# A change to a kernel

A Trainium2 kernel in raw Bass. Each change is traced through the code before it is run; then its result is given, and at the end why.

## The inputs

From the reference program:

~~~python
D_MODEL = 1024
BATCH = 1
SEQ = 512
DEPTH = 2
DEC_BATCH = 1
DEC_SEQ = 64
PAST_LEN = 512
CHUNK = 64
PLE_DIM = 256
HEAD_DIM = 64
NORM_EPS = 1e-6
NEG_BIG = -1e30
TINY = 1e-30
Q_BLOCK = 128
D_FF = 2816
MLA_HEADS = 6
MLA_Q_LORA = 256
MLA_KV_LORA = 128
MLA_NOPE = 64
MLA_ROPE = 32
MLA_V = 64
ROPE_BASE = 10000.0
SWA_HEADS = 6
SWA_KV_HEADS = 2
SWA_WINDOW = 128
SWA_WIN_CHUNKS = SWA_WINDOW // CHUNK
HG_HEADS = 4
HG_KEY = 64
HG_VAL = 64
MLA_IN = MLA_Q_LORA + MLA_KV_LORA + MLA_ROPE
SWA_IN = (SWA_HEADS + 2 * SWA_KV_HEADS) * HEAD_DIM
HG_IN = HG_HEADS * (2 * HG_KEY + 2 * HG_VAL)
D_IN = MLA_IN + SWA_IN + HG_IN
D_MIX = MLA_HEADS * MLA_V + SWA_HEADS * HEAD_DIM + HG_HEADS * HG_VAL
kernel_name = 'hybrid_mla_swa_hgrn2_streaming_step'
_drawn_inputs = setup_inputs
def setup_inputs(seed: int = 0) -> dict:
    key = jax.random.key(seed)
    ks = jax.random.split(key, 40)
    it = iter([ks[j] for j in range(40)])
    nrm = lambda shape, scale: jax.random.normal(next(it), shape, jnp.float32) * scale
    gain = lambda shape: 1.0 + 0.05 * jax.random.normal(next(it), shape, jnp.float32)
    return {
        'x_prompt': nrm((BATCH, SEQ, D_MODEL), 1.0),
        'x_sample': nrm((DEC_BATCH, DEC_SEQ, D_MODEL), 1.0),
        'p_prompt': nrm((DEPTH, BATCH, SEQ, PLE_DIM), 1.0),
        'p_sample': nrm((DEPTH, DEC_BATCH, DEC_SEQ, PLE_DIM), 1.0),
        'cache_mla_ckv': nrm((DEPTH, DEC_BATCH, PAST_LEN, MLA_KV_LORA), 1.0),
        'cache_mla_krope': nrm((DEPTH, DEC_BATCH, PAST_LEN, MLA_ROPE), 1.0),
        'cache_swa_k': nrm((DEPTH, DEC_BATCH, SWA_WINDOW, SWA_KV_HEADS, HEAD_DIM), 1.0),
        'cache_swa_v': nrm((DEPTH, DEC_BATCH, SWA_WINDOW, SWA_KV_HEADS, HEAD_DIM), 1.0),
        'state_hgrn': nrm((DEPTH, DEC_BATCH, HG_HEADS, HG_KEY, HG_VAL), 0.5),
        'ffn1_norm': gain((DEPTH, D_MODEL)),
        'ffn1_up': nrm((DEPTH, D_MODEL, 2 * D_FF), D_MODEL ** -0.5),
        'ffn1_down': nrm((DEPTH, D_FF, D_MODEL), D_FF ** -0.5),
        'mix_norm': gain((DEPTH, D_MODEL)),
        'w_in': nrm((DEPTH, D_MODEL, D_IN), D_MODEL ** -0.5),
        'mla_q_norm': gain((DEPTH, MLA_Q_LORA)),
        'mla_w_uq': nrm((DEPTH, MLA_Q_LORA, MLA_HEADS * (MLA_NOPE + MLA_ROPE)), MLA_Q_LORA ** -0.5),
        'mla_kv_norm': gain((DEPTH, MLA_KV_LORA)),
        'mla_w_ukv': nrm((DEPTH, MLA_KV_LORA, MLA_HEADS * (MLA_NOPE + MLA_V)), MLA_KV_LORA ** -0.5),
        'swa_sinks': nrm((DEPTH, SWA_HEADS), 0.5),
        'hg_lb_logits': nrm((DEPTH, HG_HEADS * HG_KEY), 0.5),
        'hg_out_norm': gain((DEPTH, HG_VAL)),
        'w_out': nrm((DEPTH, D_MIX, D_MODEL), D_MIX ** -0.5),
        'ffn2_norm': gain((DEPTH, D_MODEL)),
        'ffn2_up': nrm((DEPTH, D_MODEL, 2 * D_FF), D_MODEL ** -0.5),
        'ffn2_down': nrm((DEPTH, D_FF, D_MODEL), D_FF ** -0.5),
        'ple_norm': gain((DEPTH, D_MODEL)),
        'ple_gate': nrm((DEPTH, D_MODEL, D_MODEL), D_MODEL ** -0.5),
        'ple_proj': nrm((DEPTH, PLE_DIM, D_MODEL), PLE_DIM ** -0.5),
        'final_norm': gain((D_MODEL,)),
    }
def setup_inputs(seed=0):
    import zlib
    import numpy as np
    out = dict(_drawn_inputs(seed))
    spreads = {}
    factors = {'mla_q_norm': 8.0, 'swa_sinks': 8.0, 'hg_out_norm': 3.408, 'ple_norm': 4.861}
    for name, (base, spread) in spreads.items():
        noise = np.random.default_rng([zlib.crc32(name.encode()), seed]).standard_normal(out[name].shape)
        drawn = base * np.exp(spread * noise) if base else spread * noise
        out[name] = __import__('jax').numpy.asarray(drawn.astype(out[name].dtype))
    for name, factor in factors.items():
        out[name] = (out[name] * factor).astype(out[name].dtype)
    return out
~~~

## The kernel

This version passes the check below. Parts that the changes do not touch are left out, as marked.

~~~python
from contextlib import ExitStack
import numpy as np
import concourse.bass as bass
from concourse import mybir
F32 = mybir.dt.float32
F32R = mybir.dt.float32r
U8 = mybir.dt.uint8
ALU = mybir.AluOpType
ACT = mybir.ActivationFunctionType
AX = mybir.AxisListType
P = 128
DEPTH, D_MODEL, D_FF = 2, 1024, 2816
PROMPT, SAMPLE, PAST = 512, 64, 512
TOK = PROMPT + SAMPLE
HALF = TOK // 2
KD = D_MODEL // P
# ... lines 17 to 29 left out
BLOCKS = ((0, 128), (128, 128), (256, 128), (384, 128), (512, 64))
# ... lines 31 to 43 left out
def plan():
# ... lines 45 to 47 left out
    def chunk(name, *made):
# ... lines 49 to 51 left out
        last_use.append(len(uses) - 1)
    def ffn(f):
        for g, pairs in enumerate(FF_GROUPS):
# ... lines 55 to 61 left out
    for name in W_IN:
        if name == "spare":
            chunks[name] = len(chunks)
            last_use.append(len(uses) - 1)
# ... lines 66 to 71 left out
        if name == "swk":
            use("kr.sum")
# ... lines 74 to 85 left out
    assert len(chunks) % W_SLOTS == 0
    return chunks, uses, last_use
CH, US, LAST = plan()
N_CH = len(CH)
# ... lines 90 to 101 stand in the diff
        return (128, 256, 256, 256, 192)[v]
    return (128, 256, 384, 512, PAST + SAMPLE)[v]
def unit_tiles(u):
    kind, _, v = unit(u)
    if kind == "swa":
# ... lines 107 to 113 stand in the diff
        if u == MEAN_SQUARES + 3:
            for j in range(2):
                uses["M", j] = len(uses)
        if opens_mla_pair(u):
            for piece in PIECES:
                uses[piece, unit(u)[1]] = len(uses)
        uses["s", u] = len(uses)
    return uses
# ... lines 122 to 129 stand in the diff
    def __init__(self, ctx, nc, name, per, seed=0):
        self.sem = ctx.enter_context(nc.semaphore(name))
        self.per, self.seed = per, seed
    def at(self, layer, count, more=0):
        return layer * self.per + (count + self.seed) + more
def hybrid_step(nc, x_t, p_t, w_all, uq, ukv, par_d, logits_d, cos_sin, ident_d, ones_d, head_ones_d, comb_d,
# ... lines 136 to 138 left out
    with ctx:
        base = -(-nc.sbuf_base // 64) * 64
        top = [base]
        def place(name, shape, dt=F32, at=None):
            size = int(np.prod(shape[1:])) * (1 if dt == U8 else 4)
            offset = top[0] if at is None else at
            if at is None:
                top[0] += -(-size // 32) * 32
            return nc.alloc_sbuf_tensor_at(name, shape, dt, offset=offset)
        T_BYTES = TOK * 4
        h = place("h", [P, KD, TOK])
        region = [top[0], top[0] + 2 * KD * T_BYTES]
        top[0] += 4 * KD * T_BYTES
# ... lines 152 to 174 left out
        dense_at = top[0]
        G = place("G", [P, 2, TOK])
        hk = place("hk", [P, 2, TOK])
        hq = place("hq", [P, 2, TOK])
# ... lines 179 to 191 stand in the diff
        swq = place("swq", [P, 3, TOK])
        swk = place("swk", [P, PROMPT + 128 + SAMPLE])
        swv = place("swv", [P, 6, P])
        cq = place("cq", [P, 2, TOK])
        ckv = place("ckv", [P, PROMPT + PAST + SAMPLE])
# ... lines 197 to 199 left out
        def arena(i):
            m = Arena()
            xg_at, hid_at = region[i], region[1 - i]
            hid_lo_at = hid_at + KD * T_BYTES
            m.xg_hi = place(f"xg_hi_{i}", [P, KD, TOK], F32R, at=xg_at)
# ... lines 205 to 210 stand in the diff
            m.kr = place(f"kr_{i}", [P, TOK], at=hid_at + T_BYTES)
            m.c_root = place(f"c_root_{i}", [P, TOK], at=hid_at + 2 * T_BYTES)
            m.A = place(f"A_{i}", [P, 2, N_HG, 64], at=hid_at + 3 * T_BYTES)
            m.swvT = place(f"swvT_{i}", [P, TOK], at=hid_at + 5 * T_BYTES)
            m.eG = place(f"eG_{i}", [P, 2, TOK], at=hid_at + 6 * T_BYTES)
            m.lv_q = m.eG
            m.qG = place(f"qG_{i}", [P, 2, TOK], at=hid_lo_at)
            m.fx = place(f"fx_{i}", [P, 2, TOK], at=hid_lo_at + 2 * T_BYTES)
            m.lv_e = place(f"lv_e_{i}", [P, 2, TOK], at=hid_lo_at + 2 * T_BYTES)
            m.vT = place(f"vT_{i}", [P, 2, TOK], at=hid_lo_at + 4 * T_BYTES)
            m.kdT = place(f"kdT_{i}", [P, 2, N_HG, 64], at=hid_lo_at + 4 * T_BYTES)
            m.kd = place(f"kd_{i}", [P, 2, TOK], at=hid_lo_at + 6 * T_BYTES)
# ... lines 223 to 225 left out
            def over(name, shape):
                t = place(name, shape, at=off[0])
                off[0] += -(-int(np.prod(shape[1:])) * 4 // 32) * 32
                assert off[0] <= xg_at + 2 * KD * T_BYTES
                return t
            m.kT = over(f"kT_{i}", [P, 2, PROMPT + PAST + SAMPLE])
            m.qT = over(f"qT_{i}", [P, 2, TOK])
            m.prob = over(f"prob_{i}", [P, 2, 2, 512])
            m.probT = over(f"probT_{i}", [P, 2, 2, 512])
# ... lines 235 to 239 left out
        sq8 = place("sq8", [P, KD, TOK], at=region[1] + KD * T_BYTES)
        ps = ctx.enter_context(nc.psum_tensor("ps", [P, 8, 512], F32))
        SUM_SLOT = US["gate5"]
        def slot(u):
            return ps[:, bank(u):bank(u) + 2, 0:HALF]
# ... lines 245 to 248 left out
        def hg_bank(name):
            return 6 - 2 * (STEPS.index(name) % 2)
        def hg_flat(name):
            b0 = hg_bank(name)
            return ps[:, b0:b0 + 2, :].rearrange("p a n -> p (a n)")
        def hg_chunks(b0, first, count):
            at = 64 * (first - 4 if first >= 4 else first)
            bank_no = b0 + (1 if first >= 4 else 0)
            return ps[:, bank_no, at:at + 64 * count]
# ... lines 258 to 261 left out
        def ev(name, per, seed=0):
            return Event(ctx, nc, name, per, seed)
# ... lines 264 to 330 left out
        scored = ev("scored", UNITS)
        bound_done = ev("bound_done", UNITS)
        exp_done = ev("exp_done", UNITS // 2)
        recip_done = ev("recip_done", UNITS)
        id_ready = ev("id_ready", UNITS)
# ... lines 336 to 343 stand in the diff
        sig_done = ev("sig_done", 8)
        emb_mul = ev("emb_mul", 8)
        h_emb = ev("h_emb", 8)
# ... lines 347 to 358 stand in the diff
            engine.wait_ge(s_free[x % 2].sem, s_free[x % 2].at(layer, 2 * (x // 2 + 1)))
        def made_wait(engine, layer, x):
            engine.wait_ge(s_made[x % 2].sem, s_made[x % 2].at(layer, x // 2 + 1))
        def s_pair(x):
            return ps[:, 2 * (x % 2):2 * (x % 2) + 2, :]
        def s_flat(x):
            return s_pair(x).rearrange("p a n -> p (a n)")
        def by_itself(engine):
            engine.sem_inc(passed.sem, 1)
        UP = [(f, g, pairs) for f in ("ffn1", "ffn2") for g, pairs in enumerate(FF_GROUPS)]
        def hid_before(f, g):
            return sum(FF_GROUPS[:g]) + (22 if f == "ffn2" else 0)
        @block.sync
        def _(sp):
# ... lines 373 to 382 left out
            for dst, src in ((ones[:, :], ones_d), (cs[:, :], cos_sin), (ident[:, :], ident_d),
                             (head_ones[:, :], head_ones_d), (comb[:, :, :], comb_d), (dist[:, :], dist_d),
                             (mask_f[:, :, :], mask_d), (diag[:, :], diag_d), (lbl[:, :, :], logits_d)):
                sp.dma_start(dst, src).then_inc(const_in.sem, 16)
            for L, m in enumerate(arenas):
# ... lines 388 to 392 left out
                sp.dma_start(ckv[:, PROMPT:PROMPT + PAST], ckv_c[L]).then_inc(layer_in.sem, 16)
                sp.dma_start(swk[:, PROMPT:PROMPT + 128], swk_c[L]).then_inc(layer_in.sem, 16)
# ... lines 395 to 400 left out
                for a in range(2):
                    sp.dma_start(m.kT[64:96, a, PROMPT:PROMPT + PAST], krope_c[L]).then_inc(late_in.sem, 16)
# ... lines 403 to 406 left out
                sp.dma_start(ckv_o[L, :, 0:PROMPT], ckv[:, 0:PROMPT]).then_inc(stored.sem, 16)
                sp.dma_start(ckv_o[L, :, PROMPT:TOK], ckv[:, PROMPT + PAST:]).then_inc(stored.sem, 16)
                sp.dma_start(krope_o[L], krs[64:96, :]).then_inc(stored.sem, 16)
                sp.wait_ge(drained.sem, drained.at(L, US["swq2"] + 1))
                sp.dma_start(swk_o[L, 0], swk[:, PROMPT - 128:PROMPT]).then_inc(stored.sem, 16)
                sp.dma_start(swk_o[L, 1], swk[:, PROMPT + 64:]).then_inc(stored.sem, 16)
# ... lines 413 to 427 left out
        def _(act):
# ... lines 429 to 432 left out
            def split_hi(layer, n, more=0):
# ... lines 434 to 438 left out
                act.activation(w_hi[:, s, :], w_raw[:, n % RAW_SLOTS, :], ACT.Copy).then_inc(whi_ready.sem, 1)
# ... lines 440 to 448 left out
            def xg_split(t, gain, to):
                act.activation(to.xg_hi[:, t, :], h[:, t, :], ACT.Copy, scale=par[:, gain + t:gain + t + 1]) \
# ... lines 451 to 501 left out
            def mixer_inputs(L):
                for name in W_IN:
# ... lines 504 to 536 left out
                    if name in TAIL:
                        for n in levels_beside(TAIL.index(name) + 1):
                            exponent(L, n)
            def to_head_rows(dst, j, name):
                src = hg_flat(name)
                for a in range(2):
                    rows = slice(64 * a, 64 * a + 64)
                    for half in range(2):
                        act.activation(dst[rows, j, half:8:2, :],
                                       src[64 * half:64 * half + 64, 0:512]
                                       .rearrange("p (b k) -> p b k", b=4)[:, :, 64 * a:64 * a + 64], ACT.Copy)
                    ins = act.activation(dst[rows, j, 8, :], src[0:64, 512 + 64 * a:512 + 64 * a + 64], ACT.Copy)
                return ins
            def exponent(L, n):
                j, lv = divmod(n, LEVELS)
# ... lines 552 to 554 left out
            def head_out(L, j):
                act.wait_ge(O_made.sem, O_made.at(L, j + 1))
                for first, count in ((0, 4), (4, 5)):
                    ins = act.activation(hk[:, j, 64 * first:64 * (first + count)],
                                         hg_chunks(hg_bank(f"H{j}"), first, count), ACT.Copy, scale=0.125)
                ins.then_inc(O_out.sem, 2)
            def project(L, pr):
                act_k, act_n, act_e, act_c, act_v = (X[i, pr] for i in "KNECV")
                values = mv[pr % 2]
                made_wait(act, L, act_k)
                act.activation(m.kT[0:64, 1, 0:1024], s_flat(act_k)[64:P, :], ACT.Copy) \
                   .then_inc(s_free[act_k % 2].sem, 1)
                made_wait(act, L, act_n)
                act.activation(halves(m.qT[0:64, 1, :]), s_pair(act_n)[64:P, :, 0:HALF], ACT.Copy) \
                   .then_inc(s_free[act_n % 2].sem, 1)
                made_wait(act, L, act_e)
                for a in range(2):
                    act.activation(m.kT[0:64, a, 1024:], s_pair(act_e)[64 * a:64 * a + 64, 0, 0:64], ACT.Copy)
                act.activation(values[0:64, 8, :], s_pair(act_e)[0:64, 1, 0:P], ACT.Copy) \
                   .then_inc(s_free[act_e % 2].sem, 2)
                made_wait(act, L, act_c)
                act.activation(halves(m.qT[64:96, 1, :]), s_pair(act_c)[96:P, :, 0:HALF], ACT.Copy) \
                   .then_inc(s_free[act_c % 2].sem, 1)
                made_wait(act, L, act_v)
                act.activation(values[:, 0:8, :].rearrange("p (a t) v -> p a (t v)", a=2), s_pair(act_v), ACT.Copy) \
                   .then_inc(s_free[act_v % 2].sem, 2)
            def softmax_exp(L, u):
                kind, pr, v = unit(u)
# ... lines 583 to 587 left out
                for a in range(1 if v == 4 else 2):
                    if kind == "swa":
# ... lines 590 to 592 left out
                        if a or v == 4:
                            ins.then_inc(exp_done.sem, 1)
# ... lines 595 to 601 left out
            def copy_t(L, u):
                v, n = unit(u)[2], len(unit_tiles(u))
                act.wait_ge(turned.sem, turned.at(L, u + 1))
                if u >= 2:
                    act.wait_ge(pv_done.sem, pv_done.at(L, u - 1))
                if v == 4:
                    act.activation(m.probT[0:64, u % 2, 1, 0:P], ps[0:64, 7, 0:P], ACT.Copy)
                    act.activation(m.probT[:, u % 2, 0, 0:P * (n - 1)], ps[:, 6, 0:P * (n - 1)], ACT.Copy) \
                       .then_inc(probT_ready.sem, 1)
# ... lines 611 to 620 stand in the diff
                copy_t(L, 0)
                head_out(L, 1)
                softmax_exp(L, 2)
                for u in range(UNITS):
                    if u + 1 < UNITS:
                        copy_t(L, u + 1)
                    if u == MEAN_SQUARES:
                        for j in range(2):
                            x = X["M", j]
                            made_wait(act, L, x)
                            act.activation(halves(m.tmp[:, j, :]), s_pair(x)[:, :, 0:HALF], ACT.Sqrt,
                                           bias=eps[:, 0:1]).then_inc(s_free[x % 2].sem, 2)
                    if opens_mla_pair(u + 3):
# ... lines 634 to 650 stand in the diff
                    limits()
                mixer_inputs(L)
                attention(L)
                for t in range(KD):
# ... lines 655 to 657 left out
                act.activation(p_hi[:, :, :], p_raw[:, :, :], ACT.Copy).then_inc(p_split.sem, 1)
# ... lines 659 to 678 left out
            for c, cols in enumerate(token_half):
                act.wait_ge(last_gate.sem, c + 1)
                act.activation(gate[:, 1, cols], gate[:, 1, cols], ACT.Sigmoid).then_inc(last_sig.sem, 1)
            for c, cols in enumerate(token_half):
                act.wait_ge(last_sum.sem, c + 1)
                act.activation(r[:, cols], slot(SUM_SLOT)[:, c, :], ACT.Sqrt, bias=eps[:, 0:1]) \
                   .then_inc(last_root.sem, 1)
        @block.vector
        def _(dve):
# ... lines 688 to 691 left out
            def split_lo(layer, n, more=0):
                s = n % W_SLOTS
                dve.wait_ge(whi_ready.sem, whi_ready.at(layer, n + 1, more * 4))
                dve.tensor_tensor(w_lo[:, s, :], w_raw[:, n % RAW_SLOTS, :], w_hi[:, s, :].bitcast(F32),
                                  ALU.subtract).then_inc(wlo_ready.sem, 1)
# ... lines 697 to 712 left out
            def xg_rest(layer, t, count, gain, to):
                dve.wait_ge(xhi_ready.sem, count)
                dve.scalar_tensor_tensor(to.xg_lo[:, t, :], h[:, t, :], par[:, gain + t:gain + t + 1],
                                         to.xg_hi[:, t, :].bitcast(F32), ALU.mult, ALU.subtract) \
# ... lines 717 to 734 left out
            def limits():
# ... lines 736 to 739 left out
                dve.tensor_tensor(lbt[:, 1, :], lbl[:, 0, :], lbt[:, 0, :], ALU.subtract).then_inc(lb_step.sem, 1)
                dve.tensor_tensor(lbt[:, 2, :], lbl[:, 1, :], lbt[:, 0, :], ALU.subtract).then_inc(lb_step.sem, 1)
# ... lines 742 to 751 left out
                dve.tensor_tensor(lb_next[:, :], lbt[:, 2, :], lbt[:, 1, :], ALU.subtract).then_inc(lb_step.sem, 1)
# ... lines 753 to 819 left out
            def decays(L):
# ... lines 821 to 828 left out
                dve.tensor_tensor(blocks64(m.kd[:, :, :].rearrange("p j n -> p (j n)")),
                                  g[:, :, HG_CHUNK - 1:HG_CHUNK].to_broadcast([P, 2 * N_HG, HG_CHUNK]), g,
                                  ALU.subtract).then_inc(kd_diff.sem, 1)
# ... lines 832 to 838 left out
            def mixer_inputs(L):
                for name in W_IN:
# ... lines 841 to 880 left out
                    elif name == "swk":
# ... lines 882 to 887 left out
                        dve.wait_ge(made.sem, made.at(L, US["kr.sum"] + 1))
# ... lines 889 to 902 left out
            def to_parts(L, u, dst, sample_at):
# ... lines 904 to 907 left out
                dve.tensor_tensor(dst[:, sample_at:sample_at + SAMPLE], ps[:, bank(u) + 1, PROMPT - HALF:HALF],
                                  r[:, PROMPT:], ALU.mult).then_inc(drained.sem, 1)
            def turned_values(L):
# ... lines 911 to 913 left out
                dve.tensor_copy(swv[0:64, 5, :], ps[0:64, bank(u) + 1, 0:P]).then_inc(drained.sem, 1)
# ... lines 915 to 946 left out
            def products(L, n):
# ... lines 948 to 951 left out
                def part(ap, second):
                    cut = slice(w // 2, w) if second else slice(0, w // 2)
# ... lines 954 to 958 left out
                dve.tensor_tensor(part(m.lv_q[:, n % 2, :], True), part(hq[:, j, :], True), part(e, True),
                                  ALU.mult).then_inc(lv_qk.sem, 1)
                dve.tensor_tensor(part(m.lv_k[:, n % 2, :], False), part(hk[:, j, :], False), part(e, False),
                                  ALU.mult).then_inc(lv_qk.sem, 1)
            def take(L, n):
                j, lv = divmod(n, LEVELS)
# ... lines 965 to 969 left out
                for first, count in ((0, 4), (4, 5)):
                    src, dst = blocks64(hg_chunks(b0, first, count)), m.A[:, j, first:first + count, :]
                    if lv == 0:
                        ins = dve.tensor_tensor(dst, src, diag[:, :].unsqueeze(1).to_broadcast([P, count, HG_CHUNK]),
                                                ALU.mult)
                    else:
                        ins = dve.copy_predicated(dst, mask[:, lv - 1, :].unsqueeze(1)
                                                  .to_broadcast([P, count, HG_CHUNK]), src)
                ins.then_inc(A_taken.sem, 1)
            def head_norm(L, u):
                flat = lambda t: t.rearrange("p a n -> p (a n)")
                if u in HEAD_NORM[0:2]:
                    j = HEAD_NORM.index(u)
                    slot_wait(dve, L, X["M", j])
                    dve.reciprocal(m.tmp[:, j, :], m.tmp[:, j, :]).then_inc(O_norm.sem, 1)
                if u == HEAD_NORM[2]:
# ... lines 986 to 989 left out
                if u == HEAD_NORM[3]:
                    dve.wait_ge(O_norm.sem, O_norm.at(L, 3))
                    dve.tensor_tensor(hk[:, :, :], hk[:, :, :], hg[:, :, :], ALU.mult).then_inc(O_norm.sem, 1)
                if u == HEAD_HI + 1:
                    dve.wait_ge(O_hi.sem, O_hi.at(L, 1))
                    dve.tensor_tensor(m.hid_lo[:, 6:8, :], hk[:, :, :], m.hid_hi[:, 6:8, :].bitcast(F32),
                                      ALU.subtract).then_inc(O_lo.sem, 1)
# ... lines 997 to 1009 left out
            def bias(L, u):
                _, pr, v = unit(u)
                b, x, nk = u % 2, X["s", u], unit_keys(u)
                made_wait(dve, L, x)
                for a in range(2):
                    rows = slice(64 * a, 64 * a + 64) if v == 4 else slice(0, P)
                    at = 0 if v == 4 else a
                    hd = pr + 3 * a
                    if v == 4:
                        k0 = 64 * a
                        dve.tensor_copy(score[rows, b, 0, nk:nk + 1], sink8[rows, hd:hd + 1])
# ... lines 1021 to 1025 left out
                    dve.scalar_tensor_tensor(score[rows, b, at, 0:nk], dist[rows, k0:k0 + nk],
                                             -slope / SWA_SCALE, s_pair(x)[rows, a, 0:nk],
                                             ALU.mult, ALU.add).then_inc(s_free[x % 2].sem, 1)
            def bound(L, u):
                kind, _, v = unit(u)
                b, x, nk = u % 2, X["s", u], unit_keys(u)
                n = 1 if v == 4 else 2
                if kind == "swa":
                    slot_wait(dve, L, x)
                    src = score[:, b, 0, 0:nk + 1] if v == 4 else score[:, b, :, 0:nk + 1]
                else:
                    made_wait(dve, L, x)
                    src = s_flat(x)[:, 0:nk] if v == 4 else s_pair(x)[:, :, 0:nk]
                dve.reduce_max(m.stat[:, b, 0:n], src, AX.X).then_inc(scored.sem, 1)
                dve.wait_ge(scored.sem, scored.at(L, u + 1))
                dve.tensor_scalar(m.stat[:, b, 2:2 + n], m.stat[:, b, 0:n], -SWA_SCALE if kind == "swa" else -MLA_SCALE,
                                  None, ALU.mult).then_inc(bound_done.sem, 1)
            def invert(L, u):
                b, n = u % 2, 1 if unit(u)[2] == 4 else 2
                exp_wait(dve, L, u)
# ... lines 1046 to 1057 stand in the diff
                    bias(L, u)
                    bound(L, u)
                invert(L, 0)
                bias(L, 2)
                invert(L, 1)
                bound(L, 2)
                for u in range(UNITS):
                    if opens_mla_pair(u + 3):
                        project(L, unit(u + 3)[1])
                    if u + 3 < UNITS and unit(u + 3)[0] == "swa":
                        bias(L, u + 3)
                    if u + 2 < UNITS:
# ... lines 1070 to 1080 stand in the diff
                    limits()
                mixer_inputs(L)
                attention(L)
                for t in range(KD):
                    step(L, CH[f"out{t}"])
# ... lines 1086 to 1093 left out
                dve.tensor_tensor(p_lo[:, :, :], p_raw[:, :, :], p_hi[:, :, :].bitcast(F32), ALU.subtract) \
# ... lines 1095 to 1124 left out
            for c, cols in enumerate(token_half):
                dve.tensor_tensor(gate[:, 1, cols], slot(u)[:, c, :], r[:, cols], ALU.mult).then_inc(last_gate.sem, 1)
            for c, cols in enumerate(token_half):
                dve.wait_ge(last_sig.sem, c + 1)
                dve.tensor_tensor(val[:, 1, cols], gate[:, 1, cols], pp[:, t % 4, cols], ALU.mult) \
                   .then_inc(last_mul.sem, 1)
                dve.wait_ge(last_mul.sem, c + 1)
                dve.tensor_tensor(h[:, t, cols], h[:, t, cols], val[:, 1, cols], ALU.add).then_inc(last_h.sem, 1)
                dve.wait_ge(last_h.sem, c + 1)
                dve.tensor_tensor(val[:, 0, cols], h[:, t, cols], h[:, t, cols], ALU.mult).then_inc(last_sq.sem, 1)
            for c, cols in enumerate(token_half):
                dve.wait_ge(last_root.sem, c + 1)
                dve.reciprocal(r[:, cols], r[:, cols]).then_inc(last_inv.sem, 1)
                dve.wait_ge(last_inv.sem, c + 1)
                for t in range(KD):
                    dve.scalar_tensor_tensor(m.y[:, t, cols], h[:, t, cols],
                                             par[:, PAR["next"] + t:PAR["next"] + t + 1],
                                             r[:, cols], ALU.mult, ALU.mult).then_inc(y_done.sem, 1)
        @block.gpsimd
        def _(pool):
# ... lines 1145 to 1159 left out
            def scale_identity(L, u):
                b, n = u % 2, 1 if unit(u)[2] == 4 else 2
# ... lines 1162 to 1171 left out
            for L, m in enumerate(arenas):
# ... lines 1173 to 1196 left out
        def _(pe):
# ... lines 1198 to 1231 left out
            def ffn(L, f):
                set_no = 0 if f == "ffn1" else 2
                for g, pairs in enumerate(FF_GROUPS):
# ... lines 1235 to 1252 left out
                    with pe.Fori(0, KD // 4) as i:
                        for q in range(4):
# ... lines 1255 to 1257 left out
                            dense(d0 + q, v0 + q, m.hid_hi, m.hid_lo, tuple(range(pairs)), wait=wait) \
# ... lines 1259 to 1304 left out
            def hgrn(L, name):
                kind, n = name[0], int(name[1:])
# ... lines 1307 to 1315 left out
                if kind == "D":
                    pe.wait_ge(kdT_ready.sem, kdT_ready.at(L, n + 1))
                    by_itself(pe)
                    by_half(L, 9 * n, lambda a, rows, c: state_parts(n, b0, rows, c)).then_inc(dS_made.sem, 1)
# ... lines 1320 to 1326 left out
                if kind == "H":
                    pe.wait_ge(A_taken.sem, A_taken.at(L, LEVELS * (n + 1)))
                    by_itself(pe)
                    by_half(L, 9 * n + 8, lambda a, rows, c: heads(n, b0, rows, c)).then_inc(O_made.sem, 1)
# ... lines 1331 to 1344 left out
            def half_count(at):
                order = [9 * int(x[1:]) if x[0] == "D" else 9 * int(x[1:]) + 8 if x[0] == "H" else
# ... lines 1347 to 1370 left out
            def heads(j, b0, rows, c):
                out = hg_out(b0, rows, c)
                ins = pe.matmul(out, V[rows, j, c, :], m.A[rows, j, c, :], start=True, stop=(c == 0))
                if c:
                    state = S[rows, j, c - 1 if c < N_HG - 1 else S_SAMPLE, :]
                    ins = pe.matmul(out, state, m.qG[rows, j, 64 * c:64 * c + 64], start=False, stop=True)
                return ins
            def mean_squares(L):
                pe.wait_ge(O_sq.sem, O_sq.at(L, 1))
                for j in range(2):
                    x = X["M", j]
                    b0 = take_slot(L, x)
                    for c in range(2):
                        ins = pe.matmul(ps[:, b0 + c, 0:HALF], head_ones[:, :],
# ... lines 1385 to 1389 left out
            def project(L, pr):
# ... lines 1391 to 1394 left out
                def query(x, cols):
                    b0 = take_slot(L, x)
                    for k in range(2):
                        for c in range(2):
                            ins = pe.matmul(ps[:, b0 + c, 0:HALF], uq_w[:, k, pr, cols],
                                            cq[:, k, c * HALF:(c + 1) * HALF], start=(k == 0), stop=(k == 1))
                    ins.then_inc(s_made[x % 2].sem, 1)
                query(X["R", pr], slice(0, P))
                x = X["K", pr]
                b0 = take_slot(L, x)
                for c in range(2):
                    ins = pe.matmul(ps[:, b0 + c, :], wk, ckv[:, 512 * c:512 * c + 512], start=True, stop=True)
                ins.then_inc(s_made[x % 2].sem, 1)
                query(X["N", pr], slice(P, 2 * P))
                x = X["E", pr]
                b0 = take_slot(L, x)
                pe.matmul(ps[:, b0, 0:64], wk, ckv[:, 1024:], start=True, stop=True)
                pe.matmul(ps[0:64, b0 + 1, 0:P], ckv[:, 1024:], wv, start=True, stop=True) \
# ... lines 1413 to 1415 left out
                for c in range(2):
                    ins = pe.matmul(ps[:, b0 + c, 0:HALF], comb[:, 1, :], m.tq[:, c * HALF:(c + 1) * HALF],
# ... lines 1418 to 1421 left out
                for t in range(8):
                    ins = pe.matmul(ps[:, b0 + t // 4, 128 * (t % 4):128 * (t % 4) + 128],
                                    ckv[:, 128 * t:128 * t + 128], wv, start=True, stop=True)
                ins.then_inc(s_made[x % 2].sem, 1)
            def scores(L, u):
                kind, pr, v = unit(u)
                x, nk = X["s", u], unit_keys(u)
                t0, nq = BLOCKS[v]
                b0 = take_slot(L, x)
                by_itself(pe)
                for a in range(2):
                    if kind == "swa":
                        rows = slice(64 * a, 64 * a + 64)
                        k0 = (0, 0, 128, 256, 512)[v]
                        q, keys = swq[rows, pr, t0:t0 + nq], swk[rows, k0:k0 + nk]
                        to = slice(64 * a, 64 * a + 64) if v == 4 else slice(0, P)
                        ins = pe.matmul(ps[to, b0 + a, 0:nk], q, keys, start=True, stop=True)
                        continue
                    q = m.qT[0:100, a, t0:t0 + nq]
                    if v < 4:
                        ins = pe.matmul(ps[:, b0 + a, 0:nk], q, m.kT[0:100, a, 0:nk], start=True, stop=True)
                        continue
                    to = slice(64 * a, 64 * a + 64)
                    pe.matmul(ps[to, b0, 0:512], q, m.kT[0:100, a, PROMPT:PROMPT + 512], start=True, stop=True)
                    ins = pe.matmul(ps[to, b0 + 1, 0:nk - 512], q, m.kT[0:100, a, PROMPT + 512:PROMPT + nk],
                                    start=True, stop=True)
                ins.then_inc(s_made[x % 2].sem, 1)
            def turn(L, u):
                v, tiles = unit(u)[2], unit_tiles(u)
# ... lines 1451 to 1455 left out
                for i in range(len(tiles)):
                    if v == 4:
                        last = i == len(tiles) - 1
                        kn = 64 if last else P
                        to = ps[0:64, 7, 0:P] if last else ps[:, 6, P * i:P * i + P]
                        ins = pe.matmul(to, flat[:, P * i:P * i + kn], m.scaled_id[:, u % 2, 0, :], start=True, stop=True)
                        continue
                    for a in range(2):
                        ins = pe.matmul(ps[:, 6 + a, P * i:P * i + P], m.prob[:, u % 2, a, P * i:P * i + P],
                                        m.scaled_id[:, u % 2, a, :], start=True, stop=True)
                ins.then_inc(turned.sem, 1)
            def weigh(L, u):
                kind, pr, v = unit(u)
# ... lines 1469 to 1476 stand in the diff
                    last = i == len(tiles) - 1
                    kn = 64 if v == 4 and last else P
                    for a in range(2):
                        rows = slice(64 * a, 64 * a + 64)
                        values = (swv if kind == "swa" else mv[pr % 2])[0:kn, t, rows]
                        if v == 4:
                            src = m.probT[0:kn, u % 2, 1 if last else 0, (0 if last else P * i) + 64 * a:
# ... lines 1484 to 1490 stand in the diff
                scores(L, 2)
                turn(L, 0)
                for u in range(UNITS):
                    opens = opens_mla_pair(u + 3) or u == MEAN_SQUARES
                    if opens and u + 1 < UNITS:
                        turn(L, u + 1)
                    if u == MEAN_SQUARES:
                        mean_squares(L)
                    if opens_mla_pair(u + 3):
                        project(L, unit(u + 3)[1])
                    if u + 3 < UNITS:
                        scores(L, u + 3)
                    if not opens and u + 1 < UNITS:
                        turn(L, u + 1)
                    weigh(L, u)
            for L, m in enumerate(arenas):
                ffn(L, "ffn1")
                mixer_inputs(L)
                attention(L)
                mixed = (3, 4, 5, 6, 7, 0, 1, 2)
# ... lines 1511 to 1520 stand in the diff
                          wait=split if t == 0 else None).then_inc(made.sem, 1)
                ffn(L, "ffn2")
                pe.wait_ge(p_ready.sem, p_ready.at(L, 1))
                for half in range(2):
# ... lines 1525 to 1540 left out
            for c, cols in enumerate(token_half):
                pe.matmul(ps[:, b0 + c, 0:HALF], ones[:, :], acc[:, cols], start=True, stop=False)
            for c, cols in enumerate(token_half):
                pe.wait_ge(last_sq.sem, c + 1)
                pe.matmul(ps[:, b0 + c, 0:HALF], ones[:, :], val[:, 0, cols], start=False, stop=True) \
# ... lines 1546 to 1548 left out
def _weights(a):
    out = np.zeros((DEPTH * N_CH, P, CHUNK_W), np.float32)
    for i in range(DEPTH):
        def put(name, block):
            out[i * N_CH + CH[name], :, :block.shape[1]] = block
        for f in ("ffn1", "ffn2"):
            up, down = a[f + "_up"][i], a[f + "_down"][i]
            j = 0
            for g, pairs in enumerate(FF_GROUPS):
# ... lines 1558 to 1564 left out
        mla, swa, hgr = 0, 416, 1056
        kr = w[:, mla + 384:mla + 416]
        swapped = np.concatenate([kr[:, 16:], kr[:, :16]], axis=1)
        cols = {"ckv": w[:, 256:384], "kr": np.concatenate([kr, swapped, kr, swapped], axis=1),
                "swk": w[:, swa + 384:swa + 512], "swv": w[:, swa + 512:swa + 640]}
        for j in range(2):
            cols[f"cq{j}"] = w[:, P * j:P * (j + 1)]
            for s, name in enumerate("qfig"):
                cols[f"{name}{j}"] = w[:, hgr + 256 * s + P * j:hgr + 256 * s + P * (j + 1)]
        for j in range(3):
            cols[f"swq{j}"] = np.concatenate([w[:, swa + 64 * hd:swa + 64 * hd + 64] for hd in (j, j + 3)], axis=1)
        for name, c in cols.items():
            put(name, _chunk(c))
        order = list(range(384))
        for j in range(3):
            for hd in (j, j + 3):
                order += list(range(384 + 64 * hd, 384 + 64 * hd + 64))
        order += list(range(768, 1024))
        wo = a["w_out"][i][order]
# ... lines 1584 to 1592 left out
def _constants():
# ... lines 1594 to 1600 left out
    for i in range(ROPE):
        for a, first, to in ((0, 0, 64), (1, 0, 64), (1, 64, 96)):
            comb[first + i, a, to + i] = comb[first + 32 + i, a, to + i] = 1
# ... lines 1604 to 1641 left out
        for pr in range(3):
# ... lines 1643 to 1682 left out
~~~

## The check

Each version is built for the chip and then run in the instruction-level simulator with its race detector on. The run must end, and the outputs must be finite and agree with the reference within bounds. A version can fail by a data race, a semaphore race, a deadlock, NaN or inf, wrong values, a read of memory that it has not written, or a refusal by the build. The simulator fills memory that was never written with NaN and refuses most reads of bytes that still belong to an earlier tile.

## Change 1, to the kernel above

~~~diff
--- before.py
+++ after.py
@@ -90,12 +90,34 @@
 PAD_US = -len(US) % 4
 N_US = len(US) + PAD_US
 PAIRS, VARIANTS = 6, 5
-MEAN_SQUARES, HEAD_NORM, HEAD_HI = 17, (18, 19, 21, 22), 23
+MEAN_SQUARES, HEAD_NORM, HEAD_HI = 11, (12, 13, 15, 16), 17
 UNITS = PAIRS * VARIANTS
 PIECES = ("R", "K", "N", "E", "C", "V")
+BANDED_FIRST = 4
+N_KIND = UNITS // 2
+def order():
+    units = [("swa", i) for i in range(BANDED_FIRST)]
+    for i in range(N_KIND):
+        units.append(("mla", i))
+        if BANDED_FIRST + i < N_KIND:
+            units.append(("swa", BANDED_FIRST + i))
+    return units
+ORDER = order()
 def unit(u):
-    pair, v = divmod(u, VARIANTS)
-    return ("swa" if pair < 3 else "mla"), pair % 3, v
+    kind, i = ORDER[u]
+    return kind, i // VARIANTS, i % VARIANTS
+def banded_no(u):
+    return ORDER[u][1]
+def in_small_bank(u):
+    return unit(u)[0] == "swa" or unit(u)[2] == 4
+def small_bank_no(u):
+    return sum(in_small_bank(x) for x in range(u))
+def finishes(u):
+    kind, pair, v = unit(u)
+    if kind == "swa":
+        return ("swa", pair, 0) if v == 4 else None
+    return ("mla", pair, v - 3) if v >= 3 else None
+FINISHED = [finishes(u) for u in range(UNITS) if finishes(u)]
 def unit_keys(u):
     kind, _, v = unit(u)
     if kind == "swa":
@@ -107,7 +129,7 @@
         return ((0,), (0, 1), (1, 2), (2, 3), (4, 5))[v]
     return ((0,), (0, 1), (0, 1, 2), (0, 1, 2, 3), (4, 5, 6, 7, 8))[v]
 def opens_mla_pair(u):
-    return u < UNITS and u % VARIANTS == 0 and unit(u)[0] == "mla"
+    return u < UNITS and unit(u)[0] == "mla" and unit(u)[2] == 0
 def score_uses():
     uses = {}
     for u in range(UNITS):
@@ -122,8 +144,8 @@
 X = score_uses()
 S_USES = len(X) // 2
 assert len(X) % 2 == 0
-def out_tile(pair):
-    return (pair + 3) % 6
+def out_tile(kind, pair):
+    return pair + (3 if kind == "swa" else 0)
 class Arena:
     pass
 class Event:
@@ -179,13 +201,13 @@
         hg = place("hg", [P, 2, TOK])
         gate = place("gate", [P, 2, TOK], at=dense_at)
         val = place("val", [P, 2, TOK], at=dense_at + 2 * T_BYTES)
-        mv = [place(f"mv{i}", [P, 9, P], at=dense_at + 4 * (1 - i) * T_BYTES) for i in range(2)]
         score = place("score", [P, 2, 2, 257], at=dense_at)
         p_hi = place("p_hi", [P, 2, TOK], F32R, at=dense_at + 4 * T_BYTES)
         p_lo = place("p_lo", [P, 2, TOK], F32R, at=dense_at + 6 * T_BYTES)
         v_at = top[0]
         V = place("V", [P, 2, N_HG, 64])
         S = place("S", [P, 2, N_HG + 2, 64])
+        mv = [place(f"mv{i}", [P, 9, P], at=at) for i, at in enumerate((dense_at + 4 * T_BYTES, v_at))]
         pp = place("pp", [P, 4, TOK], at=v_at)
         mask_f = place("mask_f", [P, LEVELS - 1, HG_CHUNK], at=v_at)
         e_end = place("e_end", [P, 2, N_HG])
@@ -205,6 +227,7 @@
             m.xg_lo = place(f"xg_lo_{i}", [P, KD, TOK], F32R, at=xg_at + KD * T_BYTES)
             m.hid_hi = place(f"hid_hi_{i}", [P, KD, TOK], F32R, at=hid_at)
             m.hid_lo = place(f"hid_lo_{i}", [P, KD, TOK], F32R, at=hid_lo_at)
+            m.out_raw = place(f"out_raw_{i}", [P, KD, TOK], at=hid_lo_at)
             m.tmp = place(f"tmp_{i}", [P, 2, TOK], at=hid_lo_at + 6 * T_BYTES)
             m.tq = place(f"tq_{i}", [P, TOK], at=hid_at + 2 * T_BYTES)
             m.cq1_sq = place(f"cq1_sq_{i}", [P, TOK], at=hid_at)
@@ -336,8 +359,9 @@
         turned = ev("turned", UNITS)
         probT_ready = ev("probT_ready", UNITS)
         pv_done = ev("pv_done", UNITS)
-        att_hi = ev("att_hi", 2 * PAIRS)
-        att_lo = ev("att_lo", 2 * PAIRS)
+        att_hi = ev("att_hi", len(FINISHED))
+        att_lo = ev("att_lo", len(FINISHED))
+        out_copied = ev("out_copied", N_KIND + 3)
         sample_half = ev("sample_half", 3)
         p_split = ev("p_split", 1)
         p_ready = ev("p_ready", 1)
@@ -347,12 +371,18 @@
         y_done = ev("y_done", 0)
         token_half = (slice(0, HALF), slice(HALF, TOK))
         stored = ev("stored", 16 * 10)
-        out_cols = (slice(0, PROMPT), slice(PROMPT, TOK))
-        out_flat = ps[:, 4:6, :].rearrange("p a n -> p (a n)")[:, 0:TOK]
+        def out_cols(done):
+            kind, _, part = done
+            return slice(0, TOK) if kind == "swa" else (slice(0, PROMPT), slice(PROMPT, TOK))[part]
+        def out_source(m, done):
+            kind, pair, part = done
+            if kind == "mla" and part == 0:
+                return ps[:, 4, :]
+            return m.out_raw[:, out_tile(kind, pair), out_cols(done)]
         block = ctx.enter_context(nc.Block())
         def exp_wait(engine, layer, u):
             if unit(u)[0] == "swa":
-                engine.wait_ge(exp_done.sem, exp_done.at(layer, u + 1))
+                engine.wait_ge(exp_done.sem, exp_done.at(layer, banded_no(u) + 1))
             else:
                 slot_wait(engine, layer, X["s", u])
         def slot_wait(engine, layer, x):
@@ -611,10 +641,20 @@
                 else:
                     act.activation(m.probT[:, u % 2, :, 0:P * n], ps[:, 6:8, 0:P * n], ACT.Copy) \
                        .then_inc(probT_ready.sem, 1)
-            def outputs(L, pair, part):
-                cols = out_cols[part]
-                act.wait_ge(pv_done.sem, pv_done.at(L, VARIANTS * pair + 4 + part))
-                act.activation(m.hid_hi[:, out_tile(pair), cols], out_flat[:, cols], ACT.Copy).then_inc(att_hi.sem, 1)
+            def copy_out(L, u):
+                kind, pair, v = unit(u)
+                t0, nq = BLOCKS[v]
+                act.wait_ge(pv_done.sem, pv_done.at(L, u + 1))
+                act.activation(m.out_raw[:, out_tile(kind, pair), t0:t0 + nq], ps[:, 5, 0:nq], ACT.Copy) \
+                   .then_inc(out_copied.sem, 1)
+            def outputs(L, u):
+                done = finishes(u)
+                if in_small_bank(u):
+                    act.wait_ge(out_copied.sem, out_copied.at(L, small_bank_no(u) + 1))
+                else:
+                    act.wait_ge(pv_done.sem, pv_done.at(L, u + 1))
+                act.activation(m.hid_hi[:, out_tile(*done[0:2]), out_cols(done)], out_source(m, done), ACT.Copy) \
+                   .then_inc(att_hi.sem, 1)
             def attention(L):
                 softmax_exp(L, 0)
                 softmax_exp(L, 1)
@@ -634,17 +674,17 @@
                         project(L, unit(u + 3)[1])
                     if u + 3 < UNITS:
                         softmax_exp(L, u + 3)
-                    if u % VARIANTS == 4:
-                        outputs(L, u // VARIANTS, 0)
-                    if u and u % VARIANTS == 0:
-                        outputs(L, u // VARIANTS - 1, 1)
+                    if u and finishes(u - 1):
+                        outputs(L, u - 1)
+                    if in_small_bank(u):
+                        copy_out(L, u)
                     if u == 0:
                         act.wait_ge(O_out.sem, O_out.at(L, 4))
                         act.activation(m.tmp[:, 0:2, :], hk[:, :, :], ACT.Square).then_inc(O_sq.sem, 1)
                     if u == HEAD_HI:
                         act.wait_ge(O_norm.sem, O_norm.at(L, 4))
                         act.activation(m.hid_hi[:, 6:8, :], hk[:, :, :], ACT.Copy).then_inc(O_hi.sem, 1)
-                outputs(L, PAIRS - 1, 1)
+                outputs(L, UNITS - 1)
             for L, m in enumerate(arenas):
                 ffn(L, "ffn1")
                 if L == 0:
@@ -1046,12 +1086,12 @@
                 if u >= 2:
                     dve.wait_ge(id_ready.sem, id_ready.at(L, u - 1))
                 dve.reciprocal(m.stat[:, b, 6:6 + n], m.stat[:, b, 4:4 + n]).then_inc(recip_done.sem, 1)
-            def outputs(L, pair, part):
-                cols = out_cols[part]
-                dve.wait_ge(att_hi.sem, att_hi.at(L, 2 * pair + part + 1))
-                dve.tensor_tensor(m.hid_lo[:, out_tile(pair), cols], out_flat[:, cols],
-                                  m.hid_hi[:, out_tile(pair), cols].bitcast(F32), ALU.subtract) \
-                   .then_inc(att_lo.sem, 1)
+            def outputs(L, u):
+                done = finishes(u)
+                tile, cols = out_tile(*done[0:2]), out_cols(done)
+                dve.wait_ge(att_hi.sem, att_hi.at(L, FINISHED.index(done) + 1))
+                dve.tensor_tensor(m.hid_lo[:, tile, cols], out_source(m, done),
+                                  m.hid_hi[:, tile, cols].bitcast(F32), ALU.subtract).then_inc(att_lo.sem, 1)
             def attention(L):
                 dve.wait_ge(c_norm.sem, c_norm.at(L, 5))
                 for u in range(2):
@@ -1070,11 +1110,11 @@
                         invert(L, u + 2)
                     if u + 3 < UNITS:
                         bound(L, u + 3)
-                    if u >= VARIANTS and u % VARIANTS in (0, 1):
-                        outputs(L, u // VARIANTS - 1, u % VARIANTS)
+                    if u >= 2 and finishes(u - 2):
+                        outputs(L, u - 2)
                     head_norm(L, u)
-                outputs(L, PAIRS - 1, 0)
-                outputs(L, PAIRS - 1, 1)
+                outputs(L, UNITS - 2)
+                outputs(L, UNITS - 1)
             for L, m in enumerate(arenas):
                 ffn(L, "ffn1")
                 if L == 0:
@@ -1469,8 +1509,10 @@
                 pe.wait_ge(probT_ready.sem, probT_ready.at(L, u + 1))
                 if u == 0:
                     pe.wait_ge(O_out.sem, O_out.at(L, 4))
-                if v in (0, 4) and u >= VARIANTS:
-                    pe.wait_ge(att_lo.sem, att_lo.at(L, 2 * (u // VARIANTS) - (1 if v == 0 else 0)))
+                if in_small_bank(u) and small_bank_no(u):
+                    pe.wait_ge(out_copied.sem, out_copied.at(L, small_bank_no(u)))
+                if kind == "mla" and v == 0 and pr:
+                    pe.wait_ge(att_lo.sem, att_lo.at(L, FINISHED.index(("mla", pr - 1, 0)) + 1))
                 by_itself(pe)
                 tiles = unit_tiles(u)
                 for i, t in enumerate(tiles):
@@ -1484,7 +1526,8 @@
                                         (0 if last else P * i) + 64 * a + 64]
                             to = ps[rows, 5, 0:64]
                         else:
-                            src, to = m.probT[:, u % 2, a, P * i:P * i + P], ps[rows, 4, P * v:P * v + P]
+                            src = m.probT[:, u % 2, a, P * i:P * i + P]
+                            to = ps[rows, 5, 0:P] if kind == "swa" else ps[rows, 4, P * v:P * v + P]
                         ins = pe.matmul(to, values, src, start=(i == 0), stop=last)
                 ins.then_inc(pv_done.sem, 1)
             def attention(L):
@@ -1511,10 +1554,10 @@
                 assert US["out0"] % 4 != 2
                 def split(k):
                     if k == mixed[0]:
-                        pe.wait_ge(att_lo.sem, att_lo.at(L, 2 * PAIRS - 2))
+                        pe.wait_ge(att_lo.sem, att_lo.at(L, len(FINISHED) - 2))
                         pe.wait_ge(O_lo.sem, O_lo.at(L, 1))
                     if k == mixed[-1]:
-                        pe.wait_ge(att_lo.sem, att_lo.at(L, 2 * PAIRS))
+                        pe.wait_ge(att_lo.sem, att_lo.at(L, len(FINISHED)))
                 for t in range(KD):
                     ready(L, CH[f"out{t}"], US[f"out{t}"])
                     dense(CH[f"out{t}"], US[f"out{t}"], m.hid_hi, m.hid_lo, mixed,
~~~

### Trace

1. Hunks in order.
- Constants: MEAN_SQUARES 17→11, HEAD_NORM and HEAD_HI move six earlier. `order()` interleaves kinds. New helpers are `banded_no`, `in_small_bank`, `small_bank_no`, `finishes`, `FINISHED`.
- `opens_mla_pair` tests v == 0; `out_tile(kind, pair)` is re-expressed.
- `mv` goes to (dense_at+4T, v_at), T = 2304 B.
- `m.out_raw` aliases hid_lo as F32.
- Events: att_hi and att_lo count len(FINISHED); `out_copied` counts 18.
- `out_cols` and `out_source` replace the flat two-bank view; `exp_wait` counts banded units.
- ACT: `copy_out`, new `outputs`, new calls. DVE: new `outputs`, called two units late.
- PE: weigh waits and destinations (bank 5 for banded, bank 4 for MLA v<4), and `split` counts.

2. Order by hand. Units 0–3 are swa 0–3. Then mla i sits at u=4+2i for i=0..10, with swa 4..14 at u=5,7,..25, and mla 11–14 at u=26..29. That is 30 units. MLA pairs open at 4, 14, 24, so projects run at u=1, 11, 21. X has 30+2+18 = 50 entries, which is even.

3. Does the use numbering match PE issue? s0–s3 are 0–3, pieces 4–9, s4 = 10, s5–s13 = 11–19, M = 20, 21 (listed at u=14 = 11+3), pieces 22–27, s14 = 28. PE at u=11 does turn(12), mean_squares, project(1), scores(14), the same order. Use 20 needs use 18 (s12) freed by ACT's exp at iteration 9. Use 21 needs s13's bias at DVE iteration 10. R (22) needs M0, freed by ACT at iteration 11 before its project. No cycle there.

4. FINISHED by u: 5 swa0, 10 mla0 part 0, 12 mla0 part 1, 15 swa1, 20 and 22 mla1, 25 swa2, 28 and 29 mla2. That is nine. ACT emits `outputs(L, u - 1)` through 28, then 29. DVE emits u−2 through 27, then 28 and 29. Both follow FINISHED order. `mixed` starts at tile 3: att_lo ≥ 7 covers swa 0–2 and mla 0–1; k=2 waits for 9. Counts agree.

5. out_copied: 15 swa plus three MLA v=4 units is 18 = N_KIND+3. At u=5, small_bank_no is 4, so weigh waits for 4 copies (units 0–3). At u=29 it waits for 17, the last from u=25. Layer 1 offsets by 18. Could PE overwrite bank 5 under ACT's read? `pe.wait_ge(out_copied.sem, ...small_bank_no(u))` requires the previous copy complete.

6. Bank 4: MLA v=0..3 fill 512 columns at u=4,6,8,10. ACT reads `ps[:, 4, :]` at iteration 11, and DVE reads it at 12 after att_hi, so the two readers never overlap. The next writer is u=14, waiting att_lo index 1 + 1 = 2. For u=24 the index of ("mla",1,0) is 4, so it waits for 5. Banded writes in between go to bank 5, a different bank. The a=0 and a=1 groups lie in different quadrants, and groups run one after another, so `start` clears no open sum.

7. Does anything deadlock? ACT iteration u: copy_t(u+1), project, exp(u+3), outputs(u−1), copy_out(u). copy_out(u) needs weigh(u), which needs probT of u (ACT iteration u−1) and copy_out of an earlier unit. exp(u+3) needs DVE bound(u+3), which needs PE scores(u+3), issued before weigh(u). DVE outputs(u−2) needs ACT iteration u−1, which needs DVE only through bound(u+2), iteration u−1. At u=1, PE turn(2) needs invert(2) from DVE iteration 0. HEAD_HI on ACT at 17 needs DVE iteration 16. All edges point back. ACT's own out_copied wait names copies it issued earlier.

8. exp_done: one increment per banded unit, 15 per layer; `banded_no(u) + 1` matches. score buffers: after u=4 every banded unit is odd, so b=1 is reused each time. bias(7) at DVE iteration 4 follows invert(5) at iteration 3, which waited for that exp. MLA units wait on s_free as before.

9. out_raw bytes: who last used hid_lo tiles 0–5? qG 0–1, fx/lv_e 2–3, vT/kdT 4–5. The first write is copy_out(0), tile 3, after pv_done(1). PE's weigh(0) waited O_out ≥ 4, hence both H steps, and `A_taken` at LEVELS·2 before H1, so products on lv_e and matmuls on qG and kdT are finished. Are all out_raw columns written? Banded v=0..4 cover 0–512 and 512–576; MLA v=4 writes 512–576, and part 0 reads PSUM instead. DVE then subtracts in place over identical addresses, once ACT's hid_hi copy has incremented att_hi. No 2-port danger arises, since the Trainium skill gives a tensor-tensor instruction no 2-port mode, and in0 and out coincide element for element.

10. mv. Each is 9·128·4 = 4608 B = 2T. mv[0] covers hq and is now written at u=1, not u=12. Are hq reads over? PE's project(0) follows weigh(0), whose O_out wait implies all products; ACT writes only after made E. mv[1] covers V exactly (2·9·64·4 = 4608), not S; V's last reader is the H matmuls, long before u=11. score, at dense_at with 4112 B, is now free of mv[1], which interleaving requires. mv[0] is rewritten at u=21: its last reader was u=12, and copy_t(22) has waited pv_done for u ≤ 20. pp and p_hi come after attention's weighs.

11. kT and qT rewritten at u=11: previous MLA scores end with u=12, issued at PE iteration 9, before R's made. The Trainium skill states matmuls complete in program order, so made K covers them. scores(4), use 10, waits for C (use 8) to be freed by both copying engines, and their earlier pieces precede it.

12. Early project(0): tq shares c_root's bytes. DVE waited `c_norm` 5 before unit 0, and PE project(0) follows weigh(0), so c_root, cq and ckv are settled. hid_hi tile 2 (tq) is first written at u=29, after project(2) at 21. Tile 1 (kr) is written at 21, tiles 3–4 (A) from u=6, after H. m.tmp squares live from u=0 to 11 with project(0) inside; formerly 0 to 17 with project(0) at 12 inside too.

13. After attention, out0 avoids banks 4/5 by the assert. Its `split` waits for all nine att_lo before later chunks reach them. weigh(29)'s probT wait settles banks 0–3 and 6–7.

14. Left out: the late_in waits, the start of each project, and the pool loop. Nothing printed contradicts them under the earlier project(0).

15. Weighing: no fault was found in the counts, banks or aliases. The riskiest new access is copy_out's early write over hid_lo's HGRN temporaries, closed by `pe.wait_ge(O_out.sem, O_out.at(L, 4))` before weigh(0). The remaining risk lies in unprinted waits around project(0). The forecast is a pass.

Verdict before the run: it passes the check (chance of passing: 82 in 100).

### Result

The version passed the check. It also gave the right result on a Trainium2 chip.

## Why change 1 passed

A near version failed with a data race:

~~~text
RaceCondition: Single-core race (core 0)
READ(hid_lo_0_99) without proper synchronization with prior op WRITE(hid_lo_0_99) which is DVE instruction #557, but this READ is only synchronized with DVE instructions through #556.
Prior Instruction I-4055 : DVE TensorTensor wait:S[att_hi]>=7 out=[dt.float32r@hid_lo_0_99_set+2880:[[4608, 128], [1, 576]]] in=[dt.float32@out_raw_0_100_set+2880:[[4608, 128], [1, 576]], dt.float32@hid_hi_0_98_set+2880:[[4608, 128], [1, 576]]] op=AluOpType.subtract  update:S[att_lo]++1
[cut]
~~~

From that version to this one:

~~~diff
--- before.py
+++ after.py
@@ -1555,5 +1555,5 @@
                 def split(k):
                     if k == mixed[0]:
-                        pe.wait_ge(att_lo.sem, att_lo.at(L, FINISHED.index(("mla", 1, 1)) + 1))
+                        pe.wait_ge(att_lo.sem, att_lo.at(L, len(FINISHED) - 2))
                         pe.wait_ge(O_lo.sem, O_lo.at(L, 1))
                     if k == mixed[-1]:
~~~

The place where the near version broke is the consumer's count. Interleaving makes `FINISHED` run swa0, mla0 part 0, mla0 part 1, swa1, mla1 part 0, mla1 part 1, swa2, mla2 part 0, mla2 part 1: nine entries. `mixed` starts with tiles 3, 4, 5, 6, 7, 0 and 1, and the next `att_lo` wait comes only at tile 2, so the wait at `mixed[0]` must cover everything except the two parts of tile 2. `att_lo.at(L, len(FINISHED) - 2)` asks for seven, and seven includes swa2. `k == mixed[-1]` asks for all nine before tile 2.

The near version asked for `FINISHED.index(("mla", 1, 1)) + 1`, which is 6, one short of swa2. Its message shows this. The unsynchronized write is the DVE subtract that waits `att_hi` >= 7, at `hid_lo_0_99` element 2880 = 5 × 576, which is tile 5, or `out_tile("swa", 2)`. It is instruction #557, while the read is ordered only through #556. The message does not name the reader; it is likely the PE product of `out0` on tile 5.

The rule comes from code and message: a count on an ordered semaphore covers only that many increments, so it must reach the last producer of every tile read, unless another wait covers that producer, as `O_lo` does for tiles 6 and 7. Step 4's orders show that ACT and DVE emit in `FINISHED` order.

The trace in hindsight. Step 4 decided it: "att_lo ≥ 7 covers swa 0–2 and mla 0–1" is the count the near version missed by one.
Step 6, "groups run one after another", is false: `for a in range(2)` lies inside the loop over tiles, so with two or more tiles both halves' groups are open together; disjoint quadrants keep them safe.
Step 7, "needs DVE only through bound(u+2)", is false: DVE's `outputs(15)` at 17 needs ACT past `copy_out(15)`, and weigh(14) before it waits for `att_lo` 2. That increment comes at DVE iteration 12, so there is still no cycle.
Step 13's bank claim for out0 rests on the unprinted `bank`, and step 14 named its own gaps; the pass settles those doubts for this build and these inputs.

To carry over. When units are reordered, relist the order in which results finish and check that each consumer's semaphore counts reach the last producer of every tile it reads before its next wait.
